# Rewrite of the helper that chains dependent instructions on one engine, and of its uses on GpSimd, ScalarE and VectorE

A Trainium2 kernel in raw Bass, reviewed for correctness before it was run.

## The reference

~~~python
import math
import jax
import jax.numpy as jnp
from jax import lax
import numpy as np
D_MODEL = 1024
BATCH = 1
SEQ = 128
DEPTH = 2
DEC_BATCH = 1
DEC_SEQ = 256
PAST_LEN = 128
GRID_W = 64
A_HEADS = 4
A_DH = 64
A_DV = 128
B_HEADS = 8
B_DH = 64
NA_ROWS = 8
NA_COLS = 16
C_HEADS = 4
C_DK = 64
C_DV = 128
RET_CHUNK = 128
N_BRANCH = 3
N_EXPERTS = 16
EXPERT_FF = 1024
EC_FACTOR = 2
ROPE_BASE = 10000.0
EPS = 1e-6
Q_BLOCK = 128
NEG_INF = -1e30
A_QK = A_HEADS * 2 * A_DH
A_V = A_HEADS * A_DV
B_W = B_HEADS * B_DH
C_QK = C_HEADS * C_DK
C_V = C_HEADS * C_DV
D_IN = 2 * A_QK + A_V + 3 * B_W + 2 * C_QK + 2 * C_V + N_BRANCH * D_MODEL
kernel_name = 'hybrid_diffusion_trunk_step'
def _rmsnorm(x, g):
    x32 = x.astype(jnp.float32)
    y = x32 * lax.rsqrt(jnp.mean(x32 * x32, axis=-1, keepdims=True) + EPS)
    return y.astype(x.dtype) * g
def _modulation(cvec, w_mod, b_mod):
    m = jnp.einsum('bd,de->be', jax.nn.silu(cvec), w_mod) + b_mod
    return [t[:, None, :] for t in jnp.split(m, 6, axis=-1)]
def _split_projection(h, w_in):
    b, n, _ = h.shape
    sizes = [A_QK, A_QK, A_V, B_W, B_W, B_W, C_QK, C_QK, C_V, C_V]
    offsets = [int(o) for o in np.cumsum(sizes)]
    z = jnp.einsum('bnd,de->bne', h, w_in)
    aq, ak, av, bq, bk, bv, cq, ck, cv, cg, gates = jnp.split(z, offsets, axis=-1)
    return (aq.reshape(b, n, A_HEADS, 2, A_DH), ak.reshape(b, n, A_HEADS, 2, A_DH),
            av.reshape(b, n, A_HEADS, A_DV),
            bq.reshape(b, n, B_HEADS, B_DH), bk.reshape(b, n, B_HEADS, B_DH),
            bv.reshape(b, n, B_HEADS, B_DH),
            cq.reshape(b, n, C_HEADS, C_DK), ck.reshape(b, n, C_HEADS, C_DK) * (C_DK ** -0.5),
            cv.reshape(b, n, C_HEADS, C_DV), cg, gates.reshape(b, n, N_BRANCH, D_MODEL))
def _axial_rope(x, n):
    half = A_DH // 2
    quarter = half // 2
    freqs = ROPE_BASE ** (-jnp.arange(quarter, dtype=jnp.float32) * 2.0 / half)
    t = jnp.arange(n)
    row = (t // GRID_W).astype(jnp.float32)[:, None] * freqs
    col = (t % GRID_W).astype(jnp.float32)[:, None] * freqs
    ang = jnp.concatenate([row, row, col, col], axis=-1)
    shape = (1, n) + (1,) * (x.ndim - 3) + (A_DH,)
    cos = jnp.cos(ang).reshape(shape)
    sin = jnp.sin(ang).reshape(shape)
    x32 = x.astype(jnp.float32)
    a1, a2, b1, b2 = jnp.split(x32, 4, axis=-1)
    rot = jnp.concatenate([-a2, a1, -b2, b1], axis=-1)
    return (x32 * cos + rot * sin).astype(x.dtype)
def _sweep_query_blocks(q, fn):
    b, n = q.shape[:2]
    nb = n // Q_BLOCK
    qb = jnp.moveaxis(q.reshape((b, nb, Q_BLOCK) + q.shape[2:]), 1, 0)
    out = jnp.moveaxis(lax.map(fn, qb), 0, 1)
    return out.reshape((b, n) + out.shape[3:])
def _diff_attention(q, k, v, lam):
    scale = A_DH ** -0.5
    def block(qb):
        s = jnp.einsum('bqhid,bkhid->bhiqk', qb, k).astype(jnp.float32) * scale
        p = jax.nn.softmax(s, axis=-1)
        a = p[:, :, 0] - lam * p[:, :, 1]
        return jnp.einsum('bhqk,bkhe->bqhe', a.astype(v.dtype), v)
    return _sweep_query_blocks(q, block)
def _diff_lambda(lam, lam_init):
    lam = lam.astype(jnp.float32)
    return jnp.exp(jnp.sum(lam[0] * lam[1])) - jnp.exp(jnp.sum(lam[2] * lam[3])) + lam_init
def _diff_output(o, gain, lam_init):
    b, n = o.shape[:2]
    o32 = o.astype(jnp.float32)
    on = o32 * lax.rsqrt(jnp.mean(o32 * o32, axis=-1, keepdims=True) + EPS)
    return (on.reshape(b, n, A_V).astype(o.dtype) * gain) * (1.0 - lam_init)
def _softmax_attention(q, k, v):
    scale = q.shape[-1] ** -0.5
    def block(qb):
        s = jnp.einsum('bqhd,bkhd->bhqk', qb, k).astype(jnp.float32) * scale
        p = jax.nn.softmax(s, axis=-1)
        return jnp.einsum('bhqk,bkhd->bqhd', p.astype(v.dtype), v)
    return _sweep_query_blocks(q, block)
def _neighbourhood_attention(q, k, v, ck, cv, rpb):
    b, n, h, d = q.shape
    rows = n // GRID_W
    kr = min(NA_ROWS, rows)
    kc = NA_COLS
    band = 2 * kc
    ncb = GRID_W // kc
    scale = d ** -0.5
    q_row = jnp.arange(rows)
    key_rows = jnp.clip(q_row - kr // 2, 0, rows - kr)[:, None] + jnp.arange(kr)
    q_col = jnp.arange(ncb)[:, None] * kc + jnp.arange(kc)
    band_start = jnp.clip(jnp.arange(ncb) * kc - kc // 2, 0, GRID_W - band)
    key_cols = band_start[:, None] + jnp.arange(band)
    kidx = (key_rows[:, None, :, None] * GRID_W + key_cols[None, :, None, :]).reshape(rows, ncb, kr * band)
    kg = k[:, kidx]
    vg = v[:, kidx]
    qg = q.reshape(b, rows, ncb, kc, h, d)
    s_win = jnp.einsum('brcqhd,brckhd->bhrcqk', qg, kg).astype(jnp.float32) * scale
    win_start = jnp.clip(q_col - kc // 2, 0, GRID_W - kc)
    col_ok = ((key_cols[:, None, :] >= win_start[..., None])
              & (key_cols[:, None, :] < win_start[..., None] + kc))
    col_ok = jnp.broadcast_to(col_ok[:, :, None, :], (ncb, kc, kr, band)).reshape(ncb, kc, kr * band)
    dr = key_rows - q_row[:, None] + (NA_ROWS - 1)
    dc = jnp.clip(key_cols[:, None, :] - q_col[..., None] + (NA_COLS - 1), 0, 2 * NA_COLS - 2)
    bias = rpb[:, dr[:, None, None, :, None], dc[None, :, :, None, :]].reshape(h, rows, ncb, kc, kr * band)
    s_win = jnp.where(col_ok, s_win + bias[None].astype(jnp.float32), NEG_INF)
    s_ctx = jnp.einsum('brcqhd,blhd->bhrcql', qg, ck).astype(jnp.float32) * scale
    nwin = kr * band
    p = jax.nn.softmax(jnp.concatenate([s_win, s_ctx], axis=-1), axis=-1).astype(v.dtype)
    o = (jnp.einsum('bhrcqk,brckhd->brcqhd', p[..., :nwin], vg)
         + jnp.einsum('bhrcql,blhd->brcqhd', p[..., nwin:], cv))
    return o.reshape(b, n, h, d)
def _retention_scan(q, k, v, log_gamma, s0):
    b, n, h, dk = q.shape
    dv = v.shape[-1]
    t = RET_CHUNK
    nc = n // t
    f32 = jnp.float32
    def chunks(x):
        return jnp.moveaxis(x.astype(f32).reshape((b, nc, t) + x.shape[2:]), 1, 0)
    pos = jnp.arange(t, dtype=f32)
    diff = pos[:, None] - pos[None, :]
    d_in = jnp.where((diff >= 0)[None],
                     jnp.exp(log_gamma[:, None, None] * jnp.maximum(diff, 0.0)[None]), 0.0)
    d_cross = jnp.exp(log_gamma[None, :] * (pos[:, None] + 1.0))[None, :, :, None]
    d_upd = jnp.exp(log_gamma[None, :] * (t - 1.0 - pos[:, None]))[None, :, :, None]
    g_chunk = jnp.exp(log_gamma * t)[None, :, None, None]
    def step(s, inp):
        qb, kb, vb = inp
        att = jnp.einsum('bihd,bjhd->bhij', qb, kb) * d_in[None]
        o = (jnp.einsum('bhij,bjhe->bihe', att, vb)
             + jnp.einsum('bihd,bhde->bihe', qb, s) * d_cross)
        s_new = g_chunk * s + jnp.einsum('bjhd,bjhe->bhde', kb * d_upd, vb)
        return s_new, o
    s_fin, o = lax.scan(step, s0.astype(f32), (chunks(q), chunks(k), chunks(v)))
    return jnp.moveaxis(o, 0, 1).reshape(b, n, h, dv), s_fin
def _bidirectional_retention(q, k, v, log_gamma, s0_fwd, s0_bwd):
    o_f, s_f = _retention_scan(q, k, v, log_gamma[0], s0_fwd)
    o_b, s_b = _retention_scan(jnp.flip(q, 1), jnp.flip(k, 1), jnp.flip(v, 1), log_gamma[1], s0_bwd)
    return o_f + jnp.flip(o_b, 1), s_f, s_b
def _retention_output(o, g, gain):
    b, n = o.shape[:2]
    mu = jnp.mean(o, axis=-1, keepdims=True)
    var = jnp.mean(jnp.square(o - mu), axis=-1, keepdims=True)
    on = ((o - mu) * lax.rsqrt(var + EPS)).reshape(b, n, C_V).astype(g.dtype) * gain
    return jax.nn.silu(g) * on
def _merge(gates, a_o, b_o, c_o, w_pa, w_pb, w_pc, w_o):
    b, n = a_o.shape[:2]
    br = jnp.stack([jnp.einsum('bne,ed->bnd', a_o.reshape(b, n, A_V), w_pa),
                    jnp.einsum('bne,ed->bnd', b_o.reshape(b, n, B_W), w_pb),
                    jnp.einsum('bne,ed->bnd', c_o, w_pc)], axis=2)
    merged = jnp.sum(jax.nn.sigmoid(gates) * br, axis=2)
    return jnp.einsum('bnd,de->bne', merged, w_o)
def _expert_choice_ffn(h, w_router, w_gate, w_up, w_down):
    b, n, d = h.shape
    cap = EC_FACTOR * n // N_EXPERTS
    aff = jax.nn.softmax(jnp.einsum('bnd,de->bne', h, w_router).astype(jnp.float32), axis=-1)
    g, idx = lax.top_k(jnp.swapaxes(aff, 1, 2), cap)
    xg = jax.vmap(lambda hb, ib: hb[ib])(h, idx)
    hid = jax.nn.silu(jnp.einsum('becd,edf->becf', xg, w_gate)) * jnp.einsum('becd,edf->becf', xg, w_up)
    out = jnp.einsum('becf,efd->becd', hid, w_down) * g[..., None].astype(h.dtype)
    return jax.vmap(lambda ob, ib: jnp.zeros((n, d), ob.dtype).at[ib.reshape(-1)].add(ob.reshape(-1, d)))(out, idx)
def setup_inputs(seed: int = 0) -> dict:
    key = jax.random.key(seed)
    ks = iter(jax.random.split(key, 40))
    f32 = jnp.float32
    def nrm(shape, scale):
        return jax.random.normal(next(ks), shape, f32) * scale
    gam = 1.0 - 2.0 ** (-5.0 - np.arange(C_HEADS))
    decay_logit = np.log(gam / (1.0 - gam)).astype(np.float32)
    return {
        'x_prompt': nrm((BATCH, SEQ, D_MODEL), 1.0),
        'x_sample': nrm((DEC_BATCH, DEC_SEQ, D_MODEL), 1.0),
        'cache_a_k': nrm((DEC_BATCH, DEPTH, PAST_LEN, A_HEADS, 2, A_DH), 1.0),
        'cache_a_v': nrm((DEC_BATCH, DEPTH, PAST_LEN, A_HEADS, A_DV), 1.0),
        'cache_b_k': nrm((DEC_BATCH, DEPTH, PAST_LEN, B_HEADS, B_DH), 1.0),
        'cache_b_v': nrm((DEC_BATCH, DEPTH, PAST_LEN, B_HEADS, B_DH), 1.0),
        'state_c_fwd': nrm((DEC_BATCH, DEPTH, C_HEADS, C_DK, C_DV), 0.5),
        'state_c_bwd': nrm((DEC_BATCH, DEPTH, C_HEADS, C_DK, C_DV), 0.5),
        'c': nrm((DEC_BATCH, D_MODEL), 1.0),
        'c_ctx': nrm((D_MODEL,), 1.0),
        'w_mod': nrm((DEPTH, D_MODEL, 6 * D_MODEL), 0.5 * D_MODEL ** -0.5),
        'b_mod': nrm((DEPTH, 6 * D_MODEL), 0.02),
        'norm_mix': 1.0 + nrm((DEPTH, D_MODEL), 0.02),
        'norm_ffn': 1.0 + nrm((DEPTH, D_MODEL), 0.02),
        'w_in': nrm((DEPTH, D_MODEL, D_IN), D_MODEL ** -0.5),
        'diff_lambda': nrm((DEPTH, 4, A_DH), 0.1),
        'diff_norm': 1.0 + nrm((DEPTH, A_V), 0.02),
        'na_rpb': nrm((DEPTH, B_HEADS, 2 * NA_ROWS - 1, 2 * NA_COLS - 1), 0.1),
        'ret_decay': jnp.asarray(decay_logit)[None, None, :] + nrm((DEPTH, 2, C_HEADS), 0.1),
        'ret_norm': 1.0 + nrm((DEPTH, C_V), 0.02),
        'w_proj_a': nrm((DEPTH, A_V, D_MODEL), A_V ** -0.5),
        'w_proj_b': nrm((DEPTH, B_W, D_MODEL), B_W ** -0.5),
        'w_proj_c': nrm((DEPTH, C_V, D_MODEL), C_V ** -0.5),
        'w_out': nrm((DEPTH, D_MODEL, D_MODEL), D_MODEL ** -0.5),
        'w_router': nrm((DEPTH, D_MODEL, N_EXPERTS), D_MODEL ** -0.5),
        'w_exp_gate': nrm((DEPTH, N_EXPERTS, D_MODEL, EXPERT_FF), D_MODEL ** -0.5),
        'w_exp_up': nrm((DEPTH, N_EXPERTS, D_MODEL, EXPERT_FF), D_MODEL ** -0.5),
        'w_exp_down': nrm((DEPTH, N_EXPERTS, EXPERT_FF, D_MODEL), EXPERT_FF ** -0.5),
        'norm_final': 1.0 + nrm((D_MODEL,), 0.02),
    }
def reference(x_prompt, x_sample, cache_a_k, cache_a_v, cache_b_k, cache_b_v, state_c_fwd, state_c_bwd,
              c, c_ctx, w_mod, b_mod, norm_mix, norm_ffn, w_in, diff_lambda, diff_norm, na_rpb,
              ret_decay, ret_norm, w_proj_a, w_proj_b, w_proj_c, w_out, w_router, w_exp_gate,
              w_exp_up, w_exp_down, norm_final):
    xc = x_prompt
    xl = x_sample
    n_lat = xl.shape[1]
    new_ak, new_av, new_bk, new_bv, new_sf, new_sb = [], [], [], [], [], []
    for l in range(DEPTH):
        lam_init = 0.8 - 0.6 * math.exp(-0.3 * l)
        log_gamma = jax.nn.log_sigmoid(ret_decay[l].astype(jnp.float32))
        lam = _diff_lambda(diff_lambda[l], lam_init)
        mc = _modulation(c_ctx[None], w_mod[l], b_mod[l])
        ml = _modulation(c, w_mod[l], b_mod[l])
        h = _rmsnorm(xc, norm_mix[l]) * (1.0 + mc[1]) + mc[0]
        aq, ak, av, bq, bk, bv, cq, ck, cv, cg, gates = _split_projection(h, w_in[l])
        a_o = _diff_output(_diff_attention(aq, ak, av, lam), diff_norm[l], lam_init)
        b_o = _softmax_attention(bq, bk, bv)
        zero_state = jnp.zeros((xc.shape[0], C_HEADS, C_DK, C_DV), jnp.float32)
        c_raw, s_f, s_b = _bidirectional_retention(cq, ck, cv, log_gamma, zero_state, zero_state)
        c_o = _retention_output(c_raw, cg, ret_norm[l])
        xc = xc + mc[2] * _merge(gates, a_o, b_o, c_o, w_proj_a[l], w_proj_b[l], w_proj_c[l], w_out[l])
        h = _rmsnorm(xc, norm_ffn[l]) * (1.0 + mc[4]) + mc[3]
        xc = xc + mc[5] * _expert_choice_ffn(h, w_router[l], w_exp_gate[l], w_exp_up[l], w_exp_down[l])
        new_ak.append(ak)
        new_av.append(av)
        new_bk.append(bk)
        new_bv.append(bv)
        new_sf.append(s_f.astype(xc.dtype))
        new_sb.append(s_b.astype(xc.dtype))
        h = _rmsnorm(xl, norm_mix[l]) * (1.0 + ml[1]) + ml[0]
        aq, ak, av, bq, bk, bv, cq, ck, cv, cg, gates = _split_projection(h, w_in[l])
        aq = _axial_rope(aq, n_lat)
        ak = _axial_rope(ak, n_lat)
        k_all = jnp.concatenate([ak, cache_a_k[:, l].astype(ak.dtype)], axis=1)
        v_all = jnp.concatenate([av, cache_a_v[:, l].astype(av.dtype)], axis=1)
        a_o = _diff_output(_diff_attention(aq, k_all, v_all, lam), diff_norm[l], lam_init)
        b_o = _neighbourhood_attention(bq, bk, bv, cache_b_k[:, l].astype(bq.dtype),
                                       cache_b_v[:, l].astype(bv.dtype), na_rpb[l])
        c_raw, _, _ = _bidirectional_retention(cq, ck, cv, log_gamma, state_c_fwd[:, l], state_c_bwd[:, l])
        c_o = _retention_output(c_raw, cg, ret_norm[l])
        xl = xl + ml[2] * _merge(gates, a_o, b_o, c_o, w_proj_a[l], w_proj_b[l], w_proj_c[l], w_out[l])
        h = _rmsnorm(xl, norm_ffn[l]) * (1.0 + ml[4]) + ml[3]
        xl = xl + ml[5] * _expert_choice_ffn(h, w_router[l], w_exp_gate[l], w_exp_up[l], w_exp_down[l])
    y_prompt = _rmsnorm(xc, norm_final)
    y_sample = _rmsnorm(xl, norm_final)
    return (y_prompt, y_sample, jnp.stack(new_ak, axis=1), jnp.stack(new_av, axis=1),
            jnp.stack(new_bk, axis=1), jnp.stack(new_bv, axis=1),
            jnp.stack(new_sf, axis=1), jnp.stack(new_sb, axis=1))
_drawn_inputs = setup_inputs
def setup_inputs(seed=0):
    import zlib
    import numpy as np
    out = dict(_drawn_inputs(seed))
    spreads = {}
    factors = {'cache_b_k': 2.729,
     'state_c_fwd': 2.684,
     'state_c_bwd': 2.687,
     'norm_ffn': 6.174,
     'diff_lambda': 8.0,
     'diff_norm': 8.0,
     'na_rpb': 8.0,
     'ret_norm': 8.0,
     'norm_final': 2.74}
    for name, (base, spread) in spreads.items():
        noise = np.random.default_rng([zlib.crc32(name.encode()), seed]).standard_normal(out[name].shape)
        drawn = base * np.exp(spread * noise) if base else spread * noise
        out[name] = jnp.asarray(drawn.astype(out[name].dtype))
    for name, factor in factors.items():
        out[name] = (out[name] * factor).astype(out[name].dtype)
    return out
~~~

## The kernel before

This version passed the check below.

Parts that the change does not touch are left out, as marked.

~~~python
import math
from contextlib import ExitStack
import numpy as np
import concourse.bass as bass
from concourse import mybir
F32 = mybir.dt.float32
ALU = mybir.AluOpType
ACT = mybir.ActivationFunctionType
AX_X = mybir.AxisListType.X
P = 128
D = 1024
KD = D // P
NBLK = 3
T = NBLK * P
CTX = slice(0, P)
LAT = slice(P, T)
DEPTH = 2
GRID_W = 64
HEADS_A = 4
HEADS_B = 8
HEADS_C = 4
RPB_ROWS, RPB_COLS = 15, 31
NE = 16
CAP_CTX = 2 * P // NE
CAP_LAT = 2 * (T - P) // NE
SLOTS = CAP_CTX + CAP_LAT
EPS = 1e-6
SCALE = 64 ** -0.5
NEG = -1e30
SLAB = 512
RING = 4
DENSE_SLABS = 32
EXPERT_SLABS = 6
CONST_AT = {}
# ... lines 35 to 41 left out
CONST_COLS = _at
# ... lines 43 to 88 left out
def build(nc, x_rows, cvec, cache_a_k, cache_a_v, cache_b_k, cache_b_v, state_f, state_b, w_mod, b_mod,
# ... lines 90 to 94 left out
    def sb(name, shape):
        return ctx.enter_context(nc.sbuf_tensor(name, shape, F32))
    def sem(name):
        s = ctx.enter_context(nc.semaphore(name))
        sems.append(s)
        return s
    with ctx:
# ... lines 102 to 137 left out
        keys_out = bwd_decay[:].rearrange("p h t -> p (h t)")
        def c_(name):
            a, b = CONST_AT[name]
            return const[:, a:b]
# ... lines 142 to 144 left out
        AQ, AK, BQ, BK, CQ, CK, CG = 0, 4, 8, 12, 16, 18, 20
# ... lines 146 to 184 left out
        psum = ctx.enter_context(nc.psum_tensor("psum", [P, 8, SLAB], F32))
        Z = [0, 1]
        S = [2, 3]
        TR = [4, 7]
        O = [5, 6]
# ... lines 190 to 276 left out
        acc_zero = sem("acc_zero")
        a_sq = sem("a_sq")
        crs_read = sem("crs_read")
        cg_exp = sem("cg_exp")
        pick_ready = sem("pick_ready")
        g_full = sem("g_full")
        g_read = sem("g_read")
        pgT_full = sem("pgT_full")
        pgT_read = sem("pgT_read")
        gate_h = sem("gate_h")
        up_h = sem("up_h")
        silu_ready = sem("silu_ready")
        hid_ready = sem("hid_ready")
        down_full = sem("down_full")
        down_read = sem("down_read")
        or_tr = sem("or_tr")
        or_read = sem("or_read")
        sc_full = sem("sc_full")
        sc_read = sem("sc_read")
        e_link = sem("e_link")
        V, A_, G, M = nc.vector, nc.scalar, nc.gpsimd, nc.tensor
        class Count:
            def __init__(self, signal, turn=None, per_turn=0):
                self.signal, self.turn, self.per_turn, self.n = signal, turn, per_turn, 0
            def inc_and_wait(self, eng, ins):
                ins.then_inc(self.signal, 1)
                self.n += 1
                eng.wait_ge(self.signal, self.n if self.turn is None else self.turn * self.per_turn + self.n)
        def clear_all():
            with nc.Block() as block:
                @block.sync
                def _(sp):
                    for s in sems:
                        sp.sem_clear(s)
        def transpose(out, in_):
            n = in_.shape[0]
            return M.matmul(out, in_, ident[0:n, 0:n], start=True, stop=True, is_transpose=True)
        x_in = hT[:].rearrange("p k t -> p (k t)").rearrange("p (b d) -> p b d", b=NBLK)
        with nc.Block() as block:
            @block.sync
            def _(sp):
                sp.dma_start(const[:], const_in).then_inc(rows_in, 16)
                sp.dma_start(x_in, x_rows.rearrange("(b p) d -> p b d", p=P)).then_inc(rows_in, 16)
                sp.dma_start(vec_rows[0:2 * KD, :], cvec.rearrange("g (k p) -> (g k) p", p=P)).then_inc(rows_in, 16)
            @block.tensor
            def _(pe):
                pe.wait_ge(rows_in, 48)
                for k in range(KD):
                    if k >= 4:
# ... lines 326 to 341 left out
        with nc.Fori(0, DEPTH) as layer:
            with nc.Block() as block:
                def f_of_z(g):
                    return 4 + g if g < 25 else (30 + 2 * (g - 25) if g < 29 else 37 + g - 29)
                def f_of_mod(j):
                    return j if j < 4 else 41 + j - 4
                FILLERS = 49
                Z_GROUPS = ([(0, j, "T") for j in range(4)] + [(1, j, "T") for j in range(4)]
# ... lines 350 to 354 left out
                UNITS = 12
                A_STEPS = UNITS + 2
# ... lines 357 to 371 left out
                def slab_into(n):
                    if 21 <= n < 30 and (n - 21) % 3 == 1:
                        return ring[:, n % RING].rearrange("p k n -> p (k n)").rearrange("p (k n) -> p k n", k=4)
                    return ring[:, n % RING]
                def wait_slab_free(eng, n):
                    if n < 4:
                        eng.wait_ge(z_full, f_of_mod(n) + 1)
                    elif n < 13:
                        last_group = max(g for g, (slab, _, _) in enumerate(Z_GROUPS) if slab == n - 4)
                        eng.wait_ge(z_full, f_of_z(last_group) + 1)
                    elif n < 21:
                        eng.wait_ge(z_full, f_of_mod(n - 9) + 1)
                    elif n < 30:
                        branch, which = divmod(n - 21, 3)
                        if which == 1:
                            eng.wait_ge(br_full, KD * (branch + 1))
                        else:
                            eng.wait_ge(gate_full, KD * branch + (4 if which == 0 else 8))
                    else:
                        eng.wait_ge(w_full, 4 * (n - 29))
                @block.sync
                def _(sp):
# ... lines 394 to 400 left out
                        sp.dma_start(ring[:, j % RING],
                                     w[layer, pair * 2 + e].rearrange("(k p) n -> p k n", p=P)[:, :, (s % 2) * SLAB:(s % 2 + 1) * SLAB]
                                     ).then_inc(slab_in[j % RING], 16)
                    def wait_free(pair, j):
                        e, s = divmod(j, EXPERT_SLABS)
                        sp.wait_ge((gate_h, up_h, down_full)[s // 2], pair * 4 + (2 * e + s % 2 + 1))
                    for j in range(RING):
                        wait_slab_free(sp, DENSE_SLABS - RING + j)
                        load(0, j)
                    with sp.Fori(0, NE // 2 - 1) as pair:
                        for j in range(RING, 2 * EXPERT_SLABS + RING):
                            wait_free(pair, j - RING)
                            if j < 2 * EXPERT_SLABS:
                                load(pair, j)
                            else:
                                load(pair + 1, j - 2 * EXPERT_SLABS)
                    for j in range(RING, 2 * EXPERT_SLABS):
                        wait_free(NE // 2 - 1, j - RING)
                        load(NE // 2 - 1, j)
                @block.gpsimd
                def _(pool):
                    link = Count(pool_link)
                    pool.wait_ge(decay_exp, 1)
                    four = [P, 4, P]
                    link.inc_and_wait(pool, G.tensor_tensor(in_decay[:], in_decay[:], c_("is_below").unsqueeze(1).to_broadcast(four), ALU.mult))
                    link.inc_and_wait(pool, G.tensor_tensor(bwd_decay[:], bwd_decay[:], c_("is_above").unsqueeze(1).to_broadcast(four), ALU.mult))
                    G.tensor_tensor(in_decay[:], in_decay[:], bwd_decay[:], ALU.add).then_inc(in_decay_ready, 1)
                    pool.wait_ge(bias_in, 64)
                    for b in bias:
                        v = b if b is bias1 else b[:]
                        G.tensor_tensor(v, v, c_("window").unsqueeze(1).to_broadcast([P, 32, GRID_W]), ALU.add).then_inc(bias_ready, 1)
                    pool.wait_ge(w_full, KD)
                    G.memset(acc, 0.0).then_inc(acc_zero, 1)
                @block.tensor
                def _(pe):
                    def slab_here(n):
                        pe.wait_ge(slab_in[n % RING], 16 * (n // RING + 1))
                    def bank_free(f):
                        if f >= 2:
                            pe.wait_ge(z_read, f - 1)
                        return Z[f % 2]
                    def norm_sum(bank, first):
                        for k in range(KD):
                            pe.wait_ge(sq_ready, first + k + 1)
                            M.matmul(psum[:, bank, 0:T], ones, square[:, k % 2, :], start=k == 0, stop=k == KD - 1).then_inc(sq_used, 1)
                    def mod_slab(j):
                        n = j if j < 4 else j + 9
                        f = f_of_mod(j)
                        slab_here(n)
                        bank = bank_free(f)
                        for q in range(4):
                            for k in range(KD):
                                last = M.matmul(psum[:, bank, 2 * q:2 * q + 2], ring[:, n % RING, k, q * P:(q + 1) * P],
                                                silu_c[:, k, :], start=k == 0, stop=k == KD - 1)
                        last.then_inc(z_full, 1)
                    def z_group(g):
# ... lines 457 to 459 left out
                        if j == 0:
                            slab_here(n)
                        bank = bank_free(f)
                        cols = slice(j * P, (j + 1) * P)
                        for k in range(KD):
                            if kind == "T":
                                last = M.matmul(psum[:, bank, 0:T], ring[:, n % RING, k, cols], hT[:, k, :], start=k == 0, stop=k == KD - 1)
                            else:
                                last = M.matmul(psum[:, bank, :], hT[:, k, cols], ring[:, n % RING, k, :], start=k == 0, stop=k == KD - 1)
                        last.then_inc(z_full, 1)
                    norm_sum(S[0], 0)
                    pe.wait_ge(small_in, 16 * 9)
                    transpose(psum[:, TR[1], 0:72], vec_rows[:, :]).then_inc(vec_tr, 1)
                    pe.wait_ge(cache_in, 64)
                    for rows, bank in ((akc_rows, O[0]), (bkc_rows, O[1])):
                        for c in range(4):
                            last = transpose(psum[:, bank, c * P:(c + 1) * P], rows[:, c * P:(c + 1) * P])
# ... lines 477 to 482 left out
                    for c in range(8):
                        pe.wait_ge(z_read, f_of_z(c) + 1)
                        if c >= 2:
                            pe.wait_ge(rope_done, c - 1)
                        M.matmul(psum[:, S[c % 2], 0:2 * P], c_("rot"), zT[:, AQ + c, LAT], start=True, stop=True).then_inc(rot_full, 1)
                    def keys_in_rows(first, bank):
                        for c in range(4):
                            last = transpose(psum[:, bank, c * P:(c + 1) * P], zT[:, first + c, CTX])
# ... lines 491 to 747 left out
                def _(sc):
                    for dst, src in ((vec_rows[0:48, :], b_mod[layer].rearrange("(k p) -> k p", p=P)),
                                     (vec_rows[48:56, :], norm_mix[layer].rearrange("(k p) -> k p", p=P)),
                                     (vec_rows[56:64, :], norm_ffn[layer].rearrange("(k p) -> k p", p=P)),
                                     (vec_rows[64:68, :], diff_norm[layer].rearrange("(k p) -> k p", p=P)),
                                     (vec_rows[68:72, :], ret_norm[layer].rearrange("(k p) -> k p", p=P)),
                                     (lam_rows[:].rearrange("p a d -> p (a d)"),
                                      bass.AP(diff_lambda.tensor, diff_lambda.offset + layer * 256, [[0, P], [1, 256]])),
                                     (decay[:], bass.AP(ret_decay.tensor, ret_decay.offset + layer * 8, [[0, P], [1, 8]])),
                                     (layer_c[:], layer_in[layer]),
                                     (w_r[:], w_router[layer].rearrange("(k p) e -> p k e", p=P))):
                        sc.dma_start(dst, src).then_inc(small_in, 16)
                    for dst, src in ((akc_rows, cache_a_k), (av_c, cache_a_v), (bkc_rows, cache_b_k), (bv_c, cache_b_v)):
                        sc.dma_start(dst, src[layer]).then_inc(cache_in, 16)
                    for d, src in enumerate((state_f, state_b)):
                        sc.dma_start(state0[:, d], src[layer].rearrange("(c i) k e -> (i k) c e", c=2)).then_inc(state_in, 16)
                    for b in range(2):
                        for half in range(2):
                            q_row = 2 * b + half
                            skew = bass.AP(rpb_rev.tensor,
                                           rpb_rev.offset + layer * (HEADS_B * RPB_ROWS * RPB_COLS) + ((7 - q_row) * HEADS_B * RPB_COLS + 15 - (GRID_W - 1)),
                                           [[1, GRID_W], [RPB_COLS, 4 * HEADS_B], [1, GRID_W]])
                            dst = (bias[b] if b else bias[b][:])[GRID_W * half:GRID_W * (half + 1)]
                            sc.dma_start(dst, skew).then_inc(bias_in, 16)
                    link = Count(act_link)
                    def squares(first):
                        for k in range(KD):
                            if first + k >= 2:
                                sc.wait_ge(sq_used, first + k - 1)
                            if first:
                                sc.wait_ge(w_read, k + 1)
                            A_.activation(square[:, k % 2, :], xT[:, k, :], ACT.Square).then_inc(sq_ready, 1)
                    def inverse_rms(bank, n):
                        sc.wait_ge(sq_used, n)
                        link.inc_and_wait(sc, A_.activation(rs[:], psum[:, bank, 0:T], ACT.Ln, scale=1.0 / D, bias=c_("eps")))
                        A_.activation(rs[:], rs[:], ACT.Exp, scale=-0.5).then_inc(rs_ready, 1)
                    def modulate(first, scale, shift):
                        for k in range(KD):
                            sc.wait_ge(norm_mul, first + k + 1)
                            for g, cols in enumerate((CTX, LAT)):
                                last = A_.activation(hT[:, k, cols], tmp[:, k % 2, cols], ACT.Identity,
                                                     bias=modT[:, shift + k, g:g + 1], scale=scale[:, k, g:g + 1])
                            last.then_inc(h_ready, 1)
                    A_.preload_act_table_set("natural_log_exp_and_others")
                    squares(0)
                    inverse_rms(S[0], KD)
                    sc.wait_ge(lam_sum, 1)
                    A_.activation(lamb[:, 2:4], lamb[:, 0:2], ACT.Exp).then_inc(lam_exp, 1)
                    sc.wait_ge(abs_ready, 1)
                    link.inc_and_wait(sc, A_.activation(decay_t[:, 1], decay_t[:, 0], ACT.Exp, scale=-1.0))
                    A_.activation(decay_t[:, 2], decay_t[:, 1], ACT.Ln, bias=c_("one")).then_inc(ln_ready, 1)
                    sc.wait_ge(decay_ready, 1)
                    for h in range(HEADS_C):
                        A_.activation(in_decay[:, h], c_("below"), ACT.Exp, scale=decay[:, h:h + 1])
                        last = A_.activation(bwd_decay[:, h], c_("above"), ACT.Exp, scale=decay[:, 4 + h:5 + h])
                    last.then_inc(decay_exp, 1)
                    for d, (row, col) in enumerate((("since", "k_until"), ("until", "k_since"))):
                        for c in range(2):
                            for i in range(2):
                                part = slice(64 * i, 64 * i + 64)
                                h = 4 * d + 2 * c + i
                                A_.activation(q_decay[part, d, c, :], c_(row)[part], ACT.Exp, scale=decay[part, h:h + 1])
                        A_.activation(k_decay[:, d, :], decay[:, 4 * d:4 * d + 4], ACT.Exp, scale=c_(col))
                    for i in range(2):
                        part = slice(64 * i, 64 * i + 64)
                        last = A_.activation(chunk_decay[part], decay[part].rearrange("p (d c i) -> p d c i", d=2, c=2)[:, :, :, i],
                                             ACT.Exp, scale=float(P))
                    last.then_inc(chunk_ready, 1)
                    for n, (dst, bank) in enumerate(((akcT, O[0]), (bkcT, O[1]))):
                        sc.wait_ge(kc_tr, n + 1)
                        A_.activation(dst[:].rearrange("p c t -> p (c t)"), psum[:, bank, :], ACT.Copy).then_inc(kc_ev, 1)
                    def read_mod(j):
                        f = f_of_mod(j)
                        sc.wait_ge(z_full, f + 1)
                        A_.activation(modT[:, 4 * j:4 * j + 4, :].rearrange("p k g -> p (k g)"), psum[:, Z[f % 2], 0:8], ACT.Copy).then_inc(z_read, 1)
                    def read_z(g):
# ... lines 824 to 829 left out
                        else:
                            chunk = {0: AQ, 1: AK, 3: BQ, 4: BK, 6: CQ, 8: CG}[slab] + j
                            s = SCALE if chunk in (CK, CK + 1) else 1.0
                            A_.activation(zT[:, chunk, :], psum[:, Z[f % 2], 0:T], ACT.Copy, scale=s).then_inc(z_read, 1)
                    for j in range(4):
                        read_mod(j)
# ... lines 836 to 883 left out
                    for t in range(A_STEPS):
# ... lines 885 to 893 left out
                        if t < 4:
                            f = 29 + 2 * t
                            sc.wait_ge(z_full, f + 1)
                            if t >= 2:
                                sc.wait_ge(a_done, t - 1)
                            A_.activation(tmp[:, t % 2, :], psum[:, Z[f % 2], 0:T], ACT.Ln, scale=1.0 / P, bias=c_("eps")).then_inc(z_read, 1)
                            sc.wait_ge(z_read, f + 1)
                            A_.activation(tmp[:, t % 2, :], tmp[:, t % 2, :], ACT.Exp, scale=-0.5).then_inc(nrs, 1)
                        if t < 8:
                            read_z(25 + t)
# ... lines 904 to 914 left out
                    sc.wait_ge(z_read, f_of_z(32) + 1)
                    A_.activation(cg_sig, zT[:, CG:CG + 4, :].rearrange("p c t -> p (c t)"), ACT.Exp, scale=-1.0).then_inc(cg_exp, 1)
                    sc.wait_ge(st_full, 1)
                    A_.activation(ctx_state[:].rearrange("p d c e -> p (d c e)"), psum[:, TR[0], :], ACT.Copy).then_inc(st_ev, 1)
# ... lines 919 to 921 left out
                    for m in range(3 * KD):
# ... lines 923 to 926 left out
                        if 3 <= m <= HEADS_C + 2:
                            h = m - 3
                            sc.wait_ge(cvar_full, h + 1)
                            if h >= 2:
                                sc.wait_ge(c_done, h - 1)
                            A_.activation(c_rs[:, h % 2, :], psum[:, TR[1], 0:T], ACT.Ln, scale=1.0 / P, bias=c_("eps")).then_inc(crs, 1)
                            sc.wait_ge(crs, h + 1)
                            A_.activation(c_rs[:, h % 2, :], c_rs[:, h % 2, :], ACT.Exp, scale=-0.5).then_inc(crs_read, 1)
                        if 1 <= m <= HEADS_C:
                            h = m - 1
# ... lines 937 to 941 left out
                        if m >= 2:
                            sc.wait_ge(br_read, m - 1)
                        A_.activation(gate_e[m % 2], psum[:, Z[1], 0:T], ACT.Exp, scale=-1.0).then_inc(gate_exp, 1)
                    squares(KD)
                    inverse_rms(TR[0], 2 * KD)
                    modulate(KD, scale_ffn, 24)
                    sc.wait_ge(lg_max, 1)
                    A_.activation(aff, aff, ACT.Exp).then_inc(lg_exp, 1)
                    for n in range(2 * NBLK):
                        sc.wait_ge(hr_tr, n + 1)
                        A_.activation(h_rows[:, n // 2, (n % 2) * 512:(n % 2 + 1) * 512], psum[:, O[n % 2], :], ACT.Copy).then_inc(hr_ev, 1)
                    sc.wait_ge(ko_st, 32)
                    sc.wait_ge(stored, 32)
                    A_.preload_act_table(ACT.Silu)
                    with sc.Fori(0, NE // 2) as pair:
                        for e in range(2):
                            def nth(per_expert, x):
                                return pair * (2 * per_expert) + (e * per_expert + x)
                            def flat(x):
                                return x.rearrange("p k s -> p (k s)")
                            sc.wait_ge(g_full, nth(1, 1))
                            A_.activation(flat(xgT), psum[:, O[0], 0:KD * SLOTS], ACT.Copy).then_inc(g_read, 1)
                            sc.wait_ge(gate_h, nth(2, 2))
                            A_.activation(flat(act), psum[:, S[0], 0:KD * SLOTS], ACT.Silu).then_inc(silu_ready, 1)
                            sc.wait_ge(down_full, nth(2, 2))
                            A_.activation(flat(outT), psum[:, TR[0], 0:KD * SLOTS], ACT.Copy).then_inc(down_read, 1)
                            for half in range(2):
                                sc.wait_ge(or_tr, nth(2, half + 1))
                                A_.activation(out_rows[0:SLOTS, half * 512:(half + 1) * 512], psum[0:SLOTS, Z[half], :], ACT.Copy).then_inc(or_read, 1)
                @block.vector
                def _(dve):
                    link = Count(dve_link)
                    def then(ins):
                        link.inc_and_wait(dve, ins)
                    dve.wait_ge(vec_tr, 1)
                    V.tensor_copy(vecT[:], psum[:, TR[1], 0:72]).then_inc(vec_ready, 1)
                    dve.wait_ge(vec_ready, 1)
                    dve.wait_ge(small_in, 16 * 9)
                    pairs = lam_rows[:].rearrange("p (a i) d -> p a i d", i=2)
                    prod = gate_e[0][:, 0:P].rearrange("p (a d) -> p a d", a=2)
                    then(V.tensor_tensor(prod, pairs[:, :, 0, :], pairs[:, :, 1, :], ALU.mult))
                    V.reduce_sum(lamb[:, 0:2], prod, axis=AX_X).then_inc(lam_sum, 1)
                    then(V.tensor_scalar(decay_t[:, 3], decay[:], -1.0, None, ALU.mult))
                    V.tensor_tensor(decay_t[:, 0], decay[:], decay_t[:, 3], ALU.max).then_inc(abs_ready, 1)
                    dve.wait_ge(lam_exp, 1)
                    then(V.tensor_tensor(lamb[:, 4:5], lamb[:, 3:4], lamb[:, 2:3], ALU.subtract))
                    then(V.tensor_tensor(lamb[:, 5:6], lamb[:, 4:5], layer_c[:, 0:1], ALU.subtract))
                    then(V.tensor_scalar(gain_a[:], vecT[:, 64:68], layer_c[:, 1:2], None, ALU.mult))
                    dve.wait_ge(ln_ready, 1)
                    then(V.tensor_scalar(decay_t[:, 3], decay[:], 0.0, None, ALU.min))
                    V.tensor_tensor(decay[:], decay_t[:, 3], decay_t[:, 2], ALU.subtract).then_inc(decay_ready, 1)
                    dve.wait_ge(decay_ready, 1)
                    def normed(first):
                        dve.wait_ge(rs_ready, 1 + first // KD)
                        for k in range(KD):
                            if k >= 2:
                                dve.wait_ge(h_ready, first + k - 1)
                            V.tensor_tensor(tmp[:, k % 2, :], xT[:, k, :], rs[:], ALU.mult).then_inc(norm_mul, 1)
                    dve.wait_ge(z_read, 4)
                    then(V.tensor_tensor(modT[:, 0:16, :], modT[:, 0:16, :], vecT[:, 0:16].unsqueeze(2).to_broadcast([P, 16, 2]), ALU.add))
                    V.scalar_tensor_tensor(out=scale_mix[:], in0=modT[:, 8:16, :], scalar=1.0,
                                           in1=vecT[:, 48:56].unsqueeze(2).to_broadcast([P, KD, 2]), op0=ALU.add, op1=ALU.mult).then_inc(mod1_ready, 1)
                    normed(0)
                    for c in range(8):
# ... lines 1006 to 1008 left out
                        else:
                            dve.wait_ge(h_ready, KD)
                        then(V.tensor_tensor(tmp[:, c % 2, 0:2 * P], psum[:, S[c % 2], 0:2 * P], c_("sin"), ALU.mult))
                        then(V.tensor_tensor(zT[:, AQ + c, LAT], zT[:, AQ + c, LAT], c_("cos"), ALU.mult))
                        V.tensor_tensor(zT[:, AQ + c, LAT], zT[:, AQ + c, LAT], tmp[:, c % 2, 0:2 * P], ALU.add).then_inc(rope_done, 1)
                    def row_max(n):
# ... lines 1015 to 1018 left out
                        if mixer == 0 or b == 0:
                            for i in range(2):
                                then(V.reduce_max(small[:, n % 2, 4 + i:5 + i], psum[:, S[i], 0:keys], axis=AX_X))
                            V.tensor_scalar(small[:, n % 2, 0:2], small[:, n % 2, 4:6], -SCALE, None, ALU.mult).then_inc(s_max, 1)
                        else:
                            dve.wait_ge(pT_full, n - 1)
# ... lines 1025 to 1032 left out
                            then(V.reduce_max(small[:, n % 2, 4:6], probs[:, n % 2, :, :], axis=AX_X))
                            V.tensor_scalar(small[:, n % 2, 0:2], small[:, n % 2, 4:6], -1.0, None, ALU.mult).then_inc(s_max, 1)
                    def normalise(n):
                        mixer, u = divmod(n, UNITS)
# ... lines 1037 to 1044 left out
                        else:
                            V.tensor_scalar(p0, p0, small[:, n % 2, 4:5], None, ALU.mult)
                            V.tensor_scalar(p1, p1, small[:, n % 2, 5:6], None, ALU.mult).then_inc(p_ready, 1)
                    for n in range(UNITS):
                        row_max(n)
# ... lines 1050 to 1068 left out
                    for kind, (b, d) in enumerate(((0, 0), (0, 1), (1, 0), (2, 1))):
                        rows = psum[:, S[b // 2], (b % 2) * 2 * P:(b % 2 + 1) * 2 * P].rearrange("p (h e) -> p h e", h=4)
                        V.tensor_tensor(k_dec[:, kind, :].rearrange("p (h e) -> p h e", h=4), rows,
                                        k_decay[:, d, :].unsqueeze(2).to_broadcast(heads), ALU.mult).then_inc(kr_ev, 1)
                    for d in range(2):
                        for c in range(2):
                            V.tensor_tensor(q_dec[:, d, c, :].rearrange("p (b t) -> p b t", b=2),
                                            zT[:, CQ + c, LAT].rearrange("p (b t) -> p b t", b=2),
                                            q_decay[:, d, c, :].unsqueeze(1).to_broadcast([P, 2, P]), ALU.mult).then_inc(qd_ready, 1)
                    dve.wait_ge(st_full, 2)
                    dve.wait_ge(state_in, 32)
# ... lines 1080 to 1086 left out
                    V.scalar_tensor_tensor(out=scale_ffn[:], in0=modT[:, 32:40, :], scalar=1.0,
                                           in1=vecT[:, 56:64].unsqueeze(2).to_broadcast([P, KD, 2]), op0=ALU.add, op1=ALU.mult).then_inc(mod2_ready, 1)
                    dve.wait_ge(mod2_ready, 1)
                    dve.wait_ge(in_decay_ready, 1)
                    for m in range(3 * KD):
                        branch, j = divmod(m, KD)
                        if m < HEADS_C:
# ... lines 1094 to 1097 left out
                            V.tensor_tensor(att[:, m % 2, :].rearrange("p (b t) -> p b t", b=NBLK),
                                            psum[:, S[m % 2], 0:T].rearrange("p (b t) -> p b t", b=NBLK),
                                            in_decay[:, m, :].unsqueeze(1).to_broadcast(blocks), ALU.mult).then_inc(att_ready, 1)
                        if m == 0:
                            cg = zT[:, CG:CG + 4, :].rearrange("p c t -> p (c t)")
# ... lines 1103 to 1139 left out
                    then(V.reduce_max(per_block[:, 0:3], logits, axis=AX_X))
                    V.tensor_tensor(aff, logits, per_block[:, 0:3].unsqueeze(2).to_broadcast(wide), ALU.subtract).then_inc(lg_max, 1)
                    dve.wait_ge(lg_exp, 1)
                    then(V.reduce_sum(per_block[:, 4:7], aff, axis=AX_X))
                    then(V.reciprocal(per_block[:, 8:11], per_block[:, 4:7]))
                    V.tensor_tensor(aff, aff, per_block[:, 8:11].unsqueeze(2).to_broadcast(wide), ALU.mult).then_inc(aff_ready, 1)
                    dve.wait_ge(affT_full, 1)
                    rows = slice(0, NE)
                    then(V.tensor_copy(left[rows], psum[rows, S[0], 0:T]))
                    for cols, cap, first in ((CTX, CAP_CTX, 0), (LAT, CAP_LAT, CAP_CTX)):
# ... lines 1150 to 1154 left out
                        last = V.tensor_tensor(place[rows, cols], place[rows, cols], chosen[rows, cols], ALU.mult)
                        if cols is CTX:
                            then(last)
                        else:
# ... lines 1159 to 1163 left out
                    with dve.Fori(0, NE // 2) as pair:
                        for e in range(2):
                            def nth(per_expert, x):
                                return pair * (2 * per_expert) + (e * per_expert + x)
                            def flat(x):
                                return x.rearrange("p k s -> p (k s)")
                            expert = bass.ds(pair * 2 + e, 1)
                            for b in range(NBLK):
                                V.tensor_scalar(pick[:, e, b, :], c_("slot"), slot_of[:, b, expert], None, ALU.is_equal)
                                last = V.tensor_scalar(pick_g[:, e, b, :], c_("slot"), slot_of[:, b, expert], aff[:, b, expert], ALU.is_equal, ALU.mult)
                            last.then_inc(pick_ready, 1)
                            dve.wait_ge(pgT_full, nth(1, 1))
# ... lines 1176 to 1183 left out
                    for k in range(KD):
                        for g, cols in enumerate((CTX, LAT)):
                            V.scalar_tensor_tensor(out=xT[:, k, cols], in0=acc[:, k, cols], scalar=modT[:, 40 + k, g:g + 1],
                                                   in1=xT[:, k, cols], op0=ALU.mult, op1=ALU.add)
            clear_all()
        y_rows = hT[:].rearrange("p k t -> p (k t)").rearrange("p (b d) -> p b d", b=NBLK)
        with nc.Block() as block:
            @block.sync
            def _(sp):
                sp.dma_start(vec_rows[0:KD, :], norm_final.rearrange("(k p) -> k p", p=P)).then_inc(small_in, 16)
                for b in range(NBLK):
                    sp.wait_ge(hr_ev, 2 * (b + 1))
                    sp.dma_start(y_out[b * P:(b + 1) * P, :], y_rows[:, b, :]).then_inc(stored, 16)
                sp.wait_ge(stored, 48)
            @block.scalar
            def _(sc):
                for k in range(KD):
                    if k >= 2:
                        sc.wait_ge(sq_used, k - 1)
                    A_.activation(square[:, k % 2, :], xT[:, k, :], ACT.Square).then_inc(sq_ready, 1)
                sc.wait_ge(nsum, 1)
                link = Count(act_link)
                link.inc_and_wait(sc, A_.activation(rs[:], psum[:, S[0], 0:T], ACT.Ln, scale=1.0 / D, bias=c_("eps")))
                A_.activation(rs[:], rs[:], ACT.Exp, scale=-0.5).then_inc(rs_ready, 1)
            @block.vector
            def _(dve):
                dve.wait_ge(vec_tr, 1)
                V.tensor_copy(vecT[:, 0:KD], psum[:, TR[1], 0:KD]).then_inc(vec_ready, 1)
                dve.wait_ge(vec_ready, 1)
                dve.wait_ge(rs_ready, 1)
                for k in range(KD):
                    V.scalar_tensor_tensor(out=xT[:, k, :], in0=xT[:, k, :], scalar=vecT[:, k:k + 1], in1=rs[:],
                                           op0=ALU.mult, op1=ALU.mult).then_inc(h_ready, 1)
                for n in range(2 * NBLK):
                    dve.wait_ge(hr_tr, n + 1)
                    V.tensor_copy(y_rows[:, n // 2, (n % 2) * 512:(n % 2) * 512 + 512], psum[:, n % 2, :]).then_inc(hr_ev, 1)
            @block.tensor
            def _(pe):
                pe.wait_ge(small_in, 16)
                transpose(psum[:, TR[1], 0:KD], vec_rows[0:KD, :]).then_inc(vec_tr, 1)
                for k in range(KD):
                    pe.wait_ge(sq_ready, k + 1)
                    last = M.matmul(psum[:, S[0], 0:T], ones, square[:, k % 2, :], start=k == 0, stop=k == KD - 1)
                    last.then_inc(sq_used if k < KD - 1 else nsum, 1)
# ... lines 1228 to 1235 left out
_OUTS = [("y_prompt", (1, P, D)), ("y_sample", (1, T - P, D)), ("new_a_k", (1, DEPTH, P, HEADS_A, 2, 64)),
# ... lines 1237 to 1239 left out
def kernel(**inputs):
# ... lines 1241 to 1265 left out
    for name, value in feeds:
        value = _np.ascontiguousarray(value)
        arrays[f"in_{name}"] = value
        args.append(nc.dram_tensor(f"in_{name}", value.shape, _mybir.dt.from_np(value.dtype), kind="ExternalInput").ap())
    shapes = [("y", (T, D)), ("ak", (DEPTH, P, 512)), ("av", (DEPTH, P, 512)), ("bk", (DEPTH, P, 512)),
              ("bv", (DEPTH, P, 512)), ("sf", (DEPTH, HEADS_C, 64, P)), ("sb", (DEPTH, HEADS_C, 64, P))]
    for name, shape in shapes:
        args.append(nc.dram_tensor(f"out_{name}", shape, _mybir.dt.float32, kind="ExternalOutput").ap())
# ... lines 1274 to 1279 left out
~~~

## The change

The small `Count` class kept a semaphore, a running count and an optional loop-trip offset, and every use had to pass the engine again. The change replaces it with `chain(eng, s)`, which binds the engine and the semaphore once and returns a function. That function attaches an increment to an instruction and makes the engine wait for it. The trip offset goes away, and VectorE's wrapper around `inc_and_wait` becomes the returned function itself.

~~~diff
--- before.py
+++ after.py
@@ -294,15 +294,16 @@
         sc_full = sem("sc_full")
         sc_read = sem("sc_read")
         e_link = sem("e_link")
         V, A_, G, M = nc.vector, nc.scalar, nc.gpsimd, nc.tensor
-        class Count:
-            def __init__(self, signal, turn=None, per_turn=0):
-                self.signal, self.turn, self.per_turn, self.n = signal, turn, per_turn, 0
-            def inc_and_wait(self, eng, ins):
-                ins.then_inc(self.signal, 1)
-                self.n += 1
-                eng.wait_ge(self.signal, self.n if self.turn is None else self.turn * self.per_turn + self.n)
+        def chain(eng, s):
+            n = 0
+            def then(ins):
+                nonlocal n
+                n += 1
+                ins.then_inc(s, 1)
+                eng.wait_ge(s, n)
+            return then
         def clear_all():
             with nc.Block() as block:
                 @block.sync
                 def _(sp):
@@ -418,13 +419,13 @@
                         wait_free(NE // 2 - 1, j - RING)
                         load(NE // 2 - 1, j)
                 @block.gpsimd
                 def _(pool):
-                    link = Count(pool_link)
+                    link = chain(pool, pool_link)
                     pool.wait_ge(decay_exp, 1)
                     four = [P, 4, P]
-                    link.inc_and_wait(pool, G.tensor_tensor(in_decay[:], in_decay[:], c_("is_below").unsqueeze(1).to_broadcast(four), ALU.mult))
-                    link.inc_and_wait(pool, G.tensor_tensor(bwd_decay[:], bwd_decay[:], c_("is_above").unsqueeze(1).to_broadcast(four), ALU.mult))
+                    link(G.tensor_tensor(in_decay[:], in_decay[:], c_("is_below").unsqueeze(1).to_broadcast(four), ALU.mult))
+                    link(G.tensor_tensor(bwd_decay[:], bwd_decay[:], c_("is_above").unsqueeze(1).to_broadcast(four), ALU.mult))
                     G.tensor_tensor(in_decay[:], in_decay[:], bwd_decay[:], ALU.add).then_inc(in_decay_ready, 1)
                     pool.wait_ge(bias_in, 64)
                     for b in bias:
                         v = b if b is bias1 else b[:]
@@ -768,9 +769,9 @@
                                            rpb_rev.offset + layer * (HEADS_B * RPB_ROWS * RPB_COLS) + ((7 - q_row) * HEADS_B * RPB_COLS + 15 - (GRID_W - 1)),
                                            [[1, GRID_W], [RPB_COLS, 4 * HEADS_B], [1, GRID_W]])
                             dst = (bias[b] if b else bias[b][:])[GRID_W * half:GRID_W * (half + 1)]
                             sc.dma_start(dst, skew).then_inc(bias_in, 16)
-                    link = Count(act_link)
+                    link = chain(sc, act_link)
                     def squares(first):
                         for k in range(KD):
                             if first + k >= 2:
                                 sc.wait_ge(sq_used, first + k - 1)
@@ -778,9 +779,9 @@
                                 sc.wait_ge(w_read, k + 1)
                             A_.activation(square[:, k % 2, :], xT[:, k, :], ACT.Square).then_inc(sq_ready, 1)
                     def inverse_rms(bank, n):
                         sc.wait_ge(sq_used, n)
-                        link.inc_and_wait(sc, A_.activation(rs[:], psum[:, bank, 0:T], ACT.Ln, scale=1.0 / D, bias=c_("eps")))
+                        link(A_.activation(rs[:], psum[:, bank, 0:T], ACT.Ln, scale=1.0 / D, bias=c_("eps")))
                         A_.activation(rs[:], rs[:], ACT.Exp, scale=-0.5).then_inc(rs_ready, 1)
                     def modulate(first, scale, shift):
                         for k in range(KD):
                             sc.wait_ge(norm_mul, first + k + 1)
@@ -793,9 +794,9 @@
                     inverse_rms(S[0], KD)
                     sc.wait_ge(lam_sum, 1)
                     A_.activation(lamb[:, 2:4], lamb[:, 0:2], ACT.Exp).then_inc(lam_exp, 1)
                     sc.wait_ge(abs_ready, 1)
-                    link.inc_and_wait(sc, A_.activation(decay_t[:, 1], decay_t[:, 0], ACT.Exp, scale=-1.0))
+                    link(A_.activation(decay_t[:, 1], decay_t[:, 0], ACT.Exp, scale=-1.0))
                     A_.activation(decay_t[:, 2], decay_t[:, 1], ACT.Ln, bias=c_("one")).then_inc(ln_ready, 1)
                     sc.wait_ge(decay_ready, 1)
                     for h in range(HEADS_C):
                         A_.activation(in_decay[:, h], c_("below"), ACT.Exp, scale=decay[:, h:h + 1])
@@ -969,11 +970,9 @@
                                 sc.wait_ge(or_tr, nth(2, half + 1))
                                 A_.activation(out_rows[0:SLOTS, half * 512:(half + 1) * 512], psum[0:SLOTS, Z[half], :], ACT.Copy).then_inc(or_read, 1)
                 @block.vector
                 def _(dve):
-                    link = Count(dve_link)
-                    def then(ins):
-                        link.inc_and_wait(dve, ins)
+                    then = chain(dve, dve_link)
                     dve.wait_ge(vec_tr, 1)
                     V.tensor_copy(vecT[:], psum[:, TR[1], 0:72]).then_inc(vec_ready, 1)
                     dve.wait_ge(vec_ready, 1)
                     dve.wait_ge(small_in, 16 * 9)
@@ -1201,10 +1200,10 @@
                     if k >= 2:
                         sc.wait_ge(sq_used, k - 1)
                     A_.activation(square[:, k % 2, :], xT[:, k, :], ACT.Square).then_inc(sq_ready, 1)
                 sc.wait_ge(nsum, 1)
-                link = Count(act_link)
-                link.inc_and_wait(sc, A_.activation(rs[:], psum[:, S[0], 0:T], ACT.Ln, scale=1.0 / D, bias=c_("eps")))
+                link = chain(sc, act_link)
+                link(A_.activation(rs[:], psum[:, S[0], 0:T], ACT.Ln, scale=1.0 / D, bias=c_("eps")))
                 A_.activation(rs[:], rs[:], ACT.Exp, scale=-0.5).then_inc(rs_ready, 1)
             @block.vector
             def _(dve):
                 dve.wait_ge(vec_tr, 1)
~~~

## The check

The check is the build for the chip, then a run in the instruction-level simulator with its race detector on. The run must end, and the outputs must be finite and agree with the reference within bounds. The ways it can end:

A. it passes
B. a data race: two accesses to the same memory (SBUF, PSUM or DRAM) that nothing orders, a PSUM bank conflict among them
C. a semaphore race: a wait that different increments can meet, or an increment or clear that is not ordered with a wait and can change what the wait sees
D. deadlock or hang: instructions wait on each other for ever, whether the build finds the cycle, the simulator stops, or the run times out
E. NaN or inf turns up in an output or on the way
F. wrong values: finite, but they differ from the reference by more than the check allows
G. a read of memory that was never written or still holds another tile's data, or an access out of bounds
H. the build refuses the kernel: no space, an operand or instruction that the hardware rules do not allow, or a check of the builder such as low-precision accumulation
I. the chip stops the program with an error

## The review, before the run

**What the helper emits.** The old `inc_and_wait` did `ins.then_inc(self.signal, 1)`, raised `self.n`, then waited for `self.n` when `turn` was None. The new `then` raises `n`, does `ins.then_inc(s, 1)`, then `eng.wait_ge(s, n)`. The count goes up before the wait in both, so the first call waits for 1. The order of the two Python statements before the wait does not change the emitted stream. `nonlocal n` binds the `n` of that `chain` call, so each chain has its own count. `s` and `eng` are parameters, so the loop variable in `clear_all` and the local `s = SCALE if ...` cannot reach them.

**GpSimd, `pool_link`.** Two links wait for 1 and 2. The third instruction then reads `in_decay` and `bwd_decay` and signals `in_decay_ready`. The Trainium skill's GPSIMD Engine Reference says consecutive Pool instructions are no barrier between cores; these waits are kept.

**ScalarE, `act_link`, layer block.** Three visible links run in program order:
- `inverse_rms(S[0], KD)` waits for 1.
- The `decay_t[:, 1]` Exp waits for 2.
- `inverse_rms(TR[0], 2 * KD)` waits for 3.

`inverse_rms` closes over `link`, which is assigned before the first call. No visible link stands inside `sc.Fori`. The in-place `rs` Ln then Exp is still separated by its wait.

**VectorE, `dve_link`.** `then = chain(dve, dve_link)` replaces a wrapper of the same name and one argument, so calls such as `then(V.reduce_max(per_block[:, 0:3], ...))` keep their counts. The skill's VectorE page says that DRAIN does not make a read-after-write on the same engine safe. Each such pair still has its increment and wait.

**Layer trips.** The `nc.Fori(0, DEPTH)` body is traced once, so both trips use the same constants. `clear_all()` closes each trip, and `pool_link`, `act_link` and `dve_link` start again at 0. A new `chain` is made in each engine function, so no Python count leaks between engines.

**Final block.** `link = chain(sc, act_link)` starts at 0 after the last clear. Its single link waits for 1, as before, and `rs` is ready before the Exp.

**Expert loops.** Here the lost `turn` and `per_turn` could matter. A constant wait inside `dve.Fori(0, NE // 2)` would be met early from the second of eight trips. The visible calls to `then` all stand before that loop. The visible ScalarE and VectorE loop bodies count with `nth(per_expert, x)`, which carries `pair` explicitly. The four rewritten constructions, `Count(pool_link)`, `Count(act_link)` twice and `Count(dve_link)`, all used the default `turn=None`. Any `then` in the unseen loop lines would have had that same default before, and that version passed.

**Least trusted place.** The declaration of `e_link` together with the old trip arguments suggests a former `Count(e_link, pair, ...)`. If one survived in the lines left out, for instance around the `acc` update, the build would stop on an undefined name. A remaining `link.inc_and_wait` would fail likewise. The diff touches every visible use, the ScalarE and GpSimd functions are converted throughout, and the visible loop code needs no such counter. A leftover semaphore, or direct use of it with `nth`, is the more likely reading.

**Names.** `chain` is a local of `build`, defined before the blocks. No visible code assigns that name again. The inner `then` is local to `chain` and does not clash with VectorE's `then`.

**Untouched.** PSUM bank use (`Z`, `S`, `TR`, `O`), DMA increments, ring slots, shapes, activation functions and arithmetic are all unchanged. With the emitted increments and waits the same as well, neither a new bank conflict nor an unwritten read, nor a numerical change, can come from this edit.

A 94%, B 1%, C 1%, D 1%, E 0%, F 1%, G 0%, H 2%, I 0%.

Forecast: A

## The result

The version passed the check.

## Why

**The emitted stream is the same.** The old method did `ins.then_inc(self.signal, 1)`, `self.n += 1`, then a wait for `self.n`, since `turn` was None in all four constructions the diff replaces. The new one does `n += 1`, `ins.then_inc(s, 1)`, `eng.wait_ge(s, n)`. The k-th call adds one to the semaphore and waits for k in both. Had `n += 1` come after the wait, the first call would wait for 0 and each later call for one too few. The next instruction would then no longer be held for its input. Without `nonlocal n`, the first call would stop the build on an unbound local. Neither slip was run.

**GpSimd.** The two links on `pool_link` wait for 1 and 2, and the second wait stands before the add of `in_decay` and `bwd_decay`. By the page that the review names, consecutive Pool instructions are no barrier between cores, and a wait is needed where an instruction reads partitions that a different core wrote. These three instructions read and write the same partitions, so that rule alone does not show that the two waits are needed; the edit keeps them.

**ScalarE, layer block.** The visible links run in code order: `inverse_rms(S[0], KD)`, the Exp into `decay_t[:, 1]`, then `inverse_rms(TR[0], 2 * KD)`. They wait for 1, 2 and 3. `rs` is written by Ln and then rewritten in place by Exp, and the wait stands between them. `inverse_rms` reads `link` when it is called, after `link = chain(sc, act_link)`.

**ScalarE, final block.** A new chain is made, so its count restarts at 0, just as `act_link` does in `clear_all()` at the end of each layer. Its one link waits for 1. Had the count of the layer block been carried over, the visible links alone would make this wait 4. Only one increment would follow the clear, so ScalarE would never go on. This variant was not run.

**Layer trips.** `nc.Fori(0, DEPTH)` holds one body whose chain waits are constants. They fit both trips because `clear_all()` stands inside the loop and `sems` holds every semaphore made by `sem`.

**Expert loops.** Dropping `turn` and `per_turn` would matter for a link inside `dve.Fori(0, NE // 2)`. From the second of the eight trips on, a constant wait would already be met. The visible calls to `then` come before that loop, and the visible ScalarE and VectorE loop code counts with `nth`, which contains `pair`. Any `then` in the lines left out there already had `turn=None` in the version that passed, so the edit cannot have changed it.

**Names.** The pass settles that no call to `Count` or `inc_and_wait` survives in code that the build executes. An undefined name or a missing attribute would have stopped the build.

**Not settled.** What the lines left out do with `e_link` is not visible. How much each wait in the chains is needed is also open, because no run with one removed is shown.

## On a chip

The pass says nothing about timing on a chip, and no chip run is shown. The Trainium skill's VectorE page reports stale reads measured on trn2 when two consecutive dependent VectorE instructions have no semaphore between them; by the code, every link keeps its increment and wait, so the edit opens no new gap of that kind.

## The review in hindsight

The forecast was right. The deciding step was to compare the two helpers statement by statement and then note that the four rewritten constructions "all used the default `turn=None`". That turned the most visible loss in the diff, the trip offset, into the removal of an unused path. It also covered the lines left out of the expert loop, since any `then` there had the same default in a version that passed.

The review also checked where the Python count restarts against where the semaphores are cleared, which is the other way such a helper goes wrong. The doubt it kept, a surviving use of the old class around `e_link`, could not be closed from the visible lines and was given a small chance under the build. The pass closes it for executed code. No real flaw stands out.

## What to carry to other kernels

When a helper that pairs increments with waits is rewritten, write out the k-th increment and the k-th wait for the old and the new form and compare them. Then check that the Python count restarts exactly where the semaphore is cleared. If a trip offset is dropped, look for any use of the helper inside a loop that does not clear the semaphore, and check whether the old calls ever passed that offset.
